# A change to a kernel

A Trainium2 kernel in raw Bass. Each change is traced through the code before it is run; then its result is given, and at the end why.

## The inputs

From the reference program:

~~~python
D_MODEL = 1024
BATCH = 1
SEQ = 256
DEPTH = 1
NSA_HEADS = 8
NSA_KV_HEADS = 2
NSA_HEAD_DIM = 64
CMP_BLOCK = 32
CMP_STRIDE = 16
CMP_HIDDEN = 256
SEL_BLOCK = 64
SEL_TOPK = 8
WINDOW = 512
Q_BLOCK = 64
FORCE_BONUS = 1e4
GLA_HEADS = 4
GLA_KEY_DIM = 64
GLA_VAL_DIM = 128
GLA_CHUNK = 64
GLA_GATE_RANK = 16
GLA_TAU = 16.0
ROPE_THETA = 500000.0
ROPE_DIM = NSA_HEAD_DIM // 4
N_EXPERTS = 32
TOP_K = 4
D_FF = 1024
SWIGLU_LIMIT = 7.0
SWIGLU_ALPHA = 1.702
EXPERT_BLOCK = 256
EPS = 1e-6
NEG_INF = -1e30
NSA_WIDTH = NSA_HEADS * NSA_HEAD_DIM
NSA_KV_WIDTH = NSA_KV_HEADS * NSA_HEAD_DIM
GLA_KEY_WIDTH = GLA_HEADS * GLA_KEY_DIM
GLA_WIDTH = GLA_HEADS * GLA_VAL_DIM
IN_SIZES = (NSA_WIDTH, NSA_KV_WIDTH, NSA_KV_WIDTH, NSA_KV_WIDTH, NSA_KV_WIDTH, NSA_KV_WIDTH, NSA_KV_WIDTH,
            NSA_HEADS * 3, GLA_KEY_WIDTH, GLA_KEY_WIDTH, GLA_WIDTH, GLA_GATE_RANK, GLA_WIDTH)
IN_WIDTH = sum(IN_SIZES)
kernel_name = 'hybrid_nsa_gla_moe_block'
~~~

The reference program's inputs, by name, type and shape:

~~~text
x: float32 [1, 256, 1024]
positions: int32 [1, 256]
norm1_g: float32 [1, 1024]
w_in: float32 [1, 1024, 2856]
nsa_q_norm_g: float32 [1, 64]
nsa_k_norm_g: float32 [1, 3, 64]
cmp_pos_k: float32 [1, 32, 64]
cmp_w1_k: float32 [1, 2048, 256]
cmp_w2_k: float32 [1, 256, 64]
cmp_pos_v: float32 [1, 32, 64]
cmp_w1_v: float32 [1, 2048, 256]
cmp_w2_v: float32 [1, 256, 64]
gla_w_gate: float32 [1, 16, 256]
gla_b_gate: float32 [1, 256]
gla_norm_g: float32 [1, 128]
w_out: float32 [1, 1024, 1024]
norm2_g: float32 [1, 1024]
w_router: float32 [1, 1024, 32]
b_router: float32 [1, 32]
w_gate_up: float32 [1, 32, 1024, 2048]
b_gate_up: float32 [1, 32, 2048]
w_down: float32 [1, 32, 1024, 1024]
b_down: float32 [1, 32, 1024]
~~~

## The kernel

This version passes the check below. Parts that the changes do not touch are left out, as marked.

~~~python
import math
import numpy as np
import concourse.bass as bass
from concourse import mybir
from contextlib import ExitStack
F32 = mybir.dt.float32
I32 = mybir.dt.int32
ALU = mybir.AluOpType
ACT = mybir.ActivationFunctionType
AX = mybir.AxisListType
P = 128
S, D = 256, 1024
NT = S // P
DK = D // P
DH = 64
HKV, G = 2, 4
HQ = HKV * G
NCMP, CST, CBL = 15, 16, 32
HID = 256
HKO = 32
NCW = HKO + NCMP
GH, DV, CH = 4, 128, 64
RANK = 16
GTAU = 16.0
E, TOPK, FF = 32, 4, 1024
CAP = 64
ROUNDS = S // CAP
EPS = 1e-6
NEG = -1e30
SCALE = DH ** -0.5
THETA, RD = 500000.0, 16
LIMIT, ALPHA = 7.0, 1.702
PROJ = [("w", 1024, 280), ("kv", 512, 512), ("q", 0, 512), ("gqk", 1304, 512), ("gv", 1816, 512), ("gr", 2344, 512)]
GLR_AT = 2328
NP = len(PROJ)
NF = NP + 4
NSLOT = 6
NRING = 10
PAIRS = ((0, 1), (4, 5), (6, 7), (2, 3), (8, 9))
NPAIR = len(PAIRS)
NSTEP = 5
FIRST, LAST = 3, 4
GROUPS = [-(-(E * (r + 1) - FIRST - LAST) // NSTEP) for r in range(ROUNDS)]
NPOS = NSTEP * GROUPS[-1] + FIRST + LAST + 1
SLOTW = 512 * DK
PIECES = 3
USES = NSTEP * PIECES // NPAIR
# ... lines 48 to 55 stand in the diff
QUARTERS = [(0, 0), (1, 0), (0, 1), (1, 1)]
N_SMALL = 10
N_LATE = 7
N_CONST = 20
FILLER = -3e38
MAGIC = 12582912.0
TWO_PI = (6.28125, 0.0019340515136718750, 2 * math.pi - 6.28125 - 0.0019340515136718750)
PI32 = 3.1415925
RSQRT_SEED = 1597463007.0
def heads_of(u):
    return HQ if UNITS[u][1] == 0 else HQ // 2
def exps_to(u):
    return sum(heads_of(n) for n in range(u + 1))
def decoder_layer(nc, x, positions, norm1_g, w_in, nsa_q_norm_g, nsa_k_norm_g, cmp_pos_k, cmp_w1_k, cmp_w2_k,
                  cmp_pos_v, cmp_w1_v, cmp_w2_v, gla_w_gate, gla_b_gate, gla_norm_g, w_out, norm2_g,
                  w_router, b_router, w_gate_up, b_gate_up, w_down, b_down, out):
    ctx = ExitStack()
    with ctx:
        place = [(nc.sbuf_base + 31) // 32 * 32]
        def at(name, shape, dt, offset):
            return nc.alloc_sbuf_tensor_at(name, shape, dt, offset=offset)
        def sb(name, shape, dt=F32):
            words = int(np.prod(shape[1:]))
            t = at(name, shape, dt, place[0])
            place[0] += (words * 4 + 31) // 32 * 32
            return t
        stage_at = place[0]
        stage = [sb(f"stage{i}", [P, SLOTW]) for i in range(NSLOT)]
        ident = sb("ident", [P, P])
        ones = sb("ones", [P, P])
        iota_i = sb("iota_i", [P, CAP], I32)
        iota_f = sb("iota_f", [P, CAP])
        posm = sb("posm", [P, NT, NPOS])
        gates4 = sb("gates4", [P, NT, NPOS])
        bias_t = sb("bias_t", [P, 2 * FF // P, E])
        rounds_f = sb("rounds_f", [P, 4])
        rounds_i = sb("rounds_i", [P, 1], I32)
        gt2 = sb("gt2", [P, 2 * DK])
        rs_y = sb("rs_y", [P, NT])
        xr = sb("xr", [P, NT, D])
        bdn = sb("bdn", [P, 512])
        gtt = sb("gtt", [P, S])
        extra = sb("extra", [P, SLOTW])
        spare = [place[0] + 4 * SLOTW * i for i in range(NRING - NSLOT - 1)]
        stage += [at(f"stage{NSLOT + i}", [P, SLOTW], F32, o) for i, o in enumerate(spare)]
        spare_end = place[0] + 4 * SLOTW * len(spare)
        eb = sb("eb", [P, NT, 256])
        en = sb("en", [P, NT, 256])
        es = sb("es", [P, NT, 256])
        loga = sb("loga", [P, NT, 256])
        kst = sb("kst", [P, 2, S])
        hid = sb("hid", [P, HID])
        hidt = sb("hidt", [P, 2, CH + NCW])
        qrt = sb("qrt", [P, G, S])
        assert place[0] <= spare[1]
        place[0] = spare[1]
        xt = sb("xt", [P, DK, S])
        qt = sb("qt", [P, G, S])
        sta = sb("sta", [P, 2, 3, DV])
        assert place[0] <= spare[2]
        place[0] = spare[2]
        pb_at = place[0]
        pb = sb("pb", [P, 2, HKV, 512])
        pt = sb("pt", [P, HKV, 512])
        kv = sb("kv", [P, NT, 512])
        assert place[0] <= spare_end
        place[0] = spare_end
        a_at = place[0]
        qdt = sb("qdt", [P, 2, S])
        kdt = sb("kdt", [P, 2, S])
        ats = sb("ats", [P, 2, NT, 2, P])
        b_at = place[0]
        gv = sb("gv", [P, NT, 512])
        gr = sb("gr", [P, NT, 512])
        stage.append(at(f"stage{NRING - 1}", [P, SLOTW], F32, a_at))
        assert place[0] == a_at + 4 * SLOTW
        slot_at = [stage_at + 4 * SLOTW * i for i in range(NSLOT)] + spare + [a_at]
        assert all(slot_at[b] == slot_at[a] + 4 * SLOTW for a, b in PAIRS)
        pairs = [at(f"pair{q}", [P, 2 * SLOTW], F32, slot_at[a]) for q, (a, b) in enumerate(PAIRS)]
        wrt = sb("wrt", [P, DK, E])
# ... lines 136 to 146 left out
        actf = sb("actf", [P, 4, 2, CAP])
        ys = sb("ys", [P, 512])
        onehot = sb("onehot", [P, NT, CAP])
        pgr = sb("pgr", [P, NT, 2, CAP])
        pgw = sb("pgw", [P, NT, 2, CAP])
        pgt = sb("pgt", [P, S])
        assert place[0] <= nc.sbuf_usable_end
        place[0] = shared
        rr = sb("rr", [P, NT, 12, DH])
        g12 = sb("g12", [P, 12, DH])
        vecs = sb("vecs", [1, 4 * DH + DV + E])
        gt = sb("gt", [P, NT, 24 + RANK])
        grows = sb("grows", [DK, P])
        grows2 = sb("grows2", [UP_PIECES, UP_K * P])
        glag = sb("glag", [P, DV])
        wgate = sb("wgate", [RANK + 1, 256])
        glrt = sb("glrt", [RANK + 1, S])
        w2 = sb("w2", [P, 2, 2, DH])
        cmask = sb("cmask", [P, 256])
        mc01 = sb("mc01", [P, NT, NCMP])
        mcneg = sb("mcneg", [P, NT, NCMP])
        tri = sb("tri", [P, P])
        after = sb("after", [P, P])
        blk2 = sb("blk2", [P, 2])
        gk0 = sb("gk0", [NCW, DH])
        kcn = sb("kcn", [NCW, DH])
        kcq = sb("kcq", [NCW, DH])
        vcs = sb("vcs", [NCW, DH])
        poss = sb("poss", [P, NT], I32)
        invf = sb("invf", [P, RD // 2])
        rope = sb("rope", [P, 5, NT, RD // 2])
        rtmp = sb("rtmp", [P, 4, 12, RD // 2])
        posl = sb("posl", [16, 2, P])
        post = sb("post", [P, 2, 16])
        kct = sb("kct", [P, NCMP])
        dect = sb("dect", [P, 2, 4])
        assert place[0] <= nc.sbuf_usable_end, (place[0], nc.sbuf_usable_end)
        junk = at("junk", [P, D], F32, pb_at)
        brow = at("brow", [E, 2 * FF], F32, pb_at)
        sq = at("sq", [P, 12, DH], F32, pb_at)
        tb = at("tb", [P, 2, 16, NCW], F32, a_at)
        kx = at("kx", [P, 2, HKV, P], F32, a_at + 6016)
        pcs = at("pcs", [P, NT, G, DH], F32, pb_at)
        sgr = at("sgr", [P, NT, 512], F32, shared)
        ot = at("ot", [P, DK, S], F32, a_at)
        gsq = at("gsq", [P, 2, 512], F32, shared + 4096)
        x1t = at("x1t", [P, DK, S], F32, b_at)
        sqx = gsq
        go = at("go", [P, NT, 512], F32, b_at)
        yout = at("yout", [P, NT, D], F32, yout_at)
        qd, kd, kstate = eb, en, es
        banks = [ctx.enter_context(nc.psum_tensor(f"bank{i}", [P, 512], F32)) for i in range(8)]
        up_banks, down_bank, x_bank = banks[4:6], banks[6], banks[7]
        st_used = [0]
        def stc(*shape):
            n = int(np.prod(shape))
            v = st[:, st_used[0]:st_used[0] + n]
            st_used[0] += n
            if len(shape) == 2:
                v = v.rearrange("p (a b) -> p a b", b=shape[1])
            if len(shape) == 3:
                v = v.rearrange("p (a b c) -> p a b c", b=shape[1], c=shape[2])
            return v
        ms_x, rs_x, nw_x, rq_x = stc(NT), stc(NT), stc(NT), stc(NT)
        ms_r, rs_r, nw_r = stc(NT, 12), stc(NT, 12), stc(NT, 12)
        ms_k, rs_k, nw_k = stc(1), stc(1), stc(1)
        ms_g, rs_g, nw_g = stc(NT, GH), stc(NT, GH), stc(NT, GH)
        ms_y, sd_y, nw_y, half_y = stc(NT), stc(NT), stc(NT), stc(NT)
        ms2 = stc(NT, 2)
        gsig = stc(NT, 24)
        cmax, cden = stc(NT, HQ), stc(NT, HQ)
        smax, sden, scoef = stc(len(UNITS), HQ), stc(len(UNITS), HQ), stc(len(UNITS), HQ)
        lg, lgm = stc(NT, E + TOPK), stc(NT, E + TOPK)
        top, msk, gate, lgr = stc(NT, 8), stc(NT, E), stc(NT, E), stc(NT, E)
        gsum, ntop = stc(NT), stc(NT)
        s = {n: ctx.enter_context(nc.semaphore("s_" + n)) for n in (
            "xin0 xin1 w_low grows1 grows g1_full g1t xt_full xt ms_x rsx proj_full proj small const act dve rope sin "
            "late rows_full gains glrw glrt_full glrt bias decay_full absz loga bexp dec qd qdt_full qdt at_full ats "
            "u_full sta sgr grg o_full gsq glaout kx_full kx post_full post tb h_full sigh hid ht_full hidt "
            "kc_full kcn kct_full kct gsg rn qt_full qt qr_ready qr_full qrt "
# ... lines 227 to 233 stand in the diff
            return w.rearrange("(k p) n -> p k n", p=P)
        def front_slot(i):
            width = 280 + RANK if i == 0 else 512
            return stage[i % NSLOT][:, 0:DK * width].rearrange("p (k n) -> p k n", k=DK)
        def comp_slot(i):
            return stage[i % NSLOT][:, 0:16 * HID].rearrange("p (k n) -> p k n", k=16)
        def front_arrived(eng, i):
            eng.wait_ge(s[f"stage{i % NSLOT}"], 16 * (i // NSLOT + 1))
        def front_loads(i):
            return len(range(i, NF, NSLOT)) if i < NSLOT else 0
        def piece(n, j):
            return j if n == 0 else PIECES * n - 1 + j
        def landed(eng, c, g=None):
            n = 16 * (c // NPAIR + 1)
# ... lines 248 to 254 stand in the diff
            eng.wait_ge(s[f"used{c % NPAIR}"], n if g is None else g * USES + n)
        def up_rows(q):
            return pairs[q].rearrange("p (k n) -> p k n", k=UP_K)
        def down_rows_of(q):
            return pairs[q].rearrange("p (k n) -> p k n", k=DN_K)
        def bc(ap, n):
            return ap.unsqueeze(len(ap.shape)).to_broadcast(list(ap.shape) + [n])
        w_up_v = w_gate_up[0].rearrange("e (j p i) n -> p e j (i n)", p=P, i=UP_K)
        w_dn_v = w_down[0].rearrange("e (p i) n -> p e (i n)", i=DN_K)
        def features(ti, k):
            j, i = k // UP_K, k % UP_K
            return xr[:, ti, UP_K * P * j:UP_K * P * (j + 1)].rearrange("p (q i) -> p i q", i=UP_K)[:, i, :]
        def source(e, j):
            return w_up_v[:, e, j, :] if j < UP_PIECES else w_dn_v[:, e, :]
        def half_columns(rows, half):
            return rows.rearrange("p (k b n) -> p k b n", b=2, n=512)[:, :, :, S * half:S * (half + 1)]
        def front_used(eng, i):
            if i < NP:
                eng.wait_ge(s["proj_full"], NT * (i + 1))
            elif i < NP + 2:
                eng.wait_ge(s["h_full"], i - NP + 1)
            else:
                eng.wait_ge(s["wo_full"], i - NP + 1)
        block = ctx.enter_context(nc.Block())
        @block.sync
        def _(sp):
            for ti in range(NT):
                sp.dma_start(xr[:, ti, :], x[0, ti * P:(ti + 1) * P, :]).then_inc(s[f"xin{ti}"], 16)
            w_in_v = split_k(w_in[0])
            for i in range(NF):
                if i >= NSLOT:
                    front_used(sp, i - NSLOT)
                if i < NP:
                    name, c0, width = PROJ[i]
                    src, dst = w_in_v[:, :, c0:c0 + width], front_slot(i)[:, :, 0:width]
                elif i < NP + 2:
                    src = split_k((cmp_w1_k, cmp_w1_v)[i - NP][0])
                    dst = comp_slot(i)
                else:
                    m = i - NP - 2
                    src, dst = split_k(w_out[0])[:, :, 512 * m:512 * (m + 1)], front_slot(i)
                if i == 0:
                    sp.dma_start(dst[:, 0:4, :], src[:, 0:4, :]).then_inc(s["w_low"], 16)
# ... lines 298 to 304 stand in the diff
            front_used(sp, NP)
            rows_in_place(0, 0, 0, 0, 2, "stage0")
            front_used(sp, NP + 1)
            rows_in_place(0, 0, 0, 2, 4, "ring0")
            front_used(sp, 4)
            rows_in_place(1, 0, 1, 0, 2, "stage4")
            sp.wait_ge(s["u_full"], 1)
            rows_in_place(2, 1, 0, 0, 2, "stage6")
            front_used(sp, 5)
            rows_in_place(1, 0, 1, 2, 4, "ring1")
            sp.wait_ge(s["o_full"], 1)
            rows_in_place(2, 1, 0, 2, 4, "ring2")
            sp.wait_ge(s["oc_half"], 3)
            rows_in_place(4, 0, 2, 0, 2, "down0")
            sp.wait_ge(s["wo_low"], 1)
            rows_in_place(3, 1, 1, 0, 1, "stage2")
            sp.wait_ge(s["wo_low"], 2)
            rows_in_place(3, 1, 1, 2, 3, "stage3")
            front_used(sp, NP + 2)
            rows_in_place(3, 1, 1, 1, 2, "stage2")
# ... lines 325 to 331 stand in the diff
            sp.wait_ge(s["used0"], 1)
            rows_in_place(0, 2, 0, 3, 4, "ring0")
            sp.wait_ge(s["rows_used"], 4)
# ... lines 335 to 351 stand in the diff
            sp.wait_ge(s["used0"], 2)
            rows_in_place(0, 2, 2, 3, 4, "ring0")
            sp.wait_ge(s["rows_used"], 13)
# ... lines 355 to 363 stand in the diff
                sp.wait_ge(s[f"used{c % NPAIR}"], g * USES + c // NPAIR)
            def expert_of(c):
                return (c + 1) // PIECES - (1 if (c + 1) % PIECES == UP_PIECES else 0)
            def fetch(c, g, expert):
                free(c, g)
                sp.dma_start(pairs[c % NPAIR][:], source(expert, (c + 1) % PIECES)).then_inc(s[f"ring{c % NPAIR}"], 16)
            first = 2 * NPAIR + PIECES
            with sp.Fori(0, groups) as g:
                experts = {d: sp.snap((g * NSTEP + d) % E, min_val=0, max_val=E - 1)
                           for d in sorted({expert_of(c) for c in range(first, first + NSTEP * PIECES)})}
                for c in range(first, first + NSTEP * PIECES):
                    fetch(c, g, experts[expert_of(c)])
            last = piece(FIRST + LAST - 1, 0)
            experts = {d: sp.snap((groups * NSTEP + d) % E, min_val=0, max_val=E - 1)
                       for d in range(expert_of(first), FIRST + LAST)}
            for c in range(first, last):
                fetch(c, groups, experts[expert_of(c)])
            this = experts[FIRST + LAST - 1]
            for j in range(UP_PIECES):
                free(last + j, groups)
                q = (last + j) % NPAIR
                rows_in_place(q, this, j, 0, 2, f"part{j}")
                rows_in_place(q, this, j, 2, 4, f"ring{q}")
            free(last + 2, groups)
            q = (last + 2) % NPAIR
            rows_in_place(q, experts[FIRST + LAST - 2], 2, 0, 2, "part2")
            rows_in_place(q, experts[FIRST + LAST - 2], 2, 2, 4, f"ring{q}")
            free(last + 3, groups)
            q = (last + 3) % NPAIR
            rows_in_place(q, this, 2, 0, 2, "part3")
            for half in range(2):
                sp.dma_start(half_columns(pairs[q][:, SLOTW:], half), half_columns(source(this, 2)[:, SLOTW:], half))\
                    .then_inc(s[f"tail{half + 1}"], 16)
            for half in range(2):
                for ti in range(NT):
                    sp.wait_ge(s["yout"], half * NT + ti + 1)
                    sp.wait_ge(s["yout_act"], half * NT + ti + 1)
                    sp.dma_start(out[0, ti * P:(ti + 1) * P, :].rearrange("p (b n) -> p b n", b=2)[:, :, S * half:S * (half + 1)],
                                 yout[:, ti, :].rearrange("p (b n) -> p b n", b=2)[:, :, S * half:S * (half + 1)])\
                        .then_inc(s["out"], 16)
            sp.wait_ge(s["out"], 16 * 2 * NT)
        @block.gpsimd
        def _(pool):
            c = [0]
            def step(ins):
                c[0] += 1
                ins.then_inc(s["const"], 1)
                pool.wait_ge(s["const"], c[0])
            def select(t, compare_op, fill, base, pattern, mult):
                step(nc.gpsimd.affine_select(out=t, in_=t, compare_op=compare_op, fill=fill, base=base,
                                             pattern=pattern, channel_multiplier=mult))
            step(nc.gpsimd.memset(ident[:], 0.0))
            select(ident[:], ALU.not_equal, 1.0, 0, [[-1, P]], 1)
            pool.dma_start(grows2[:], norm2_g[0].rearrange("(j q) -> j q", j=UP_PIECES)).then_inc(s["grows"], 16)
            step(nc.gpsimd.memset(glrt[:], 1.0))
            step(nc.gpsimd.memset(ones[:], 1.0))
            small = [
                (wgate[0:RANK, :], gla_w_gate[0]),
                (wgate[RANK:RANK + 1, :], gla_b_gate[0:1, :]),
                (poss[:], positions[0].rearrange("(t p) -> p t", p=P)),
                (vecs[:, 0:DH], nsa_q_norm_g[0:1, :]),
                (vecs[:, DH:4 * DH], nsa_k_norm_g.rearrange("o b d -> o (b d)")),
                (vecs[:, 4 * DH:4 * DH + DV], gla_norm_g[0:1, :]),
                (vecs[:, 4 * DH + DV:], b_router[0:1, :]),
                (brow[:], b_gate_up[0]),
                (posl[:, 0, :], cmp_pos_k[0].rearrange("(c i) d -> c (i d)", i=2)),
                (posl[:, 1, :], cmp_pos_v[0].rearrange("(c i) d -> c (i d)", i=2)),
            ]
            late = [
                (w2[:, 0, :, :], split_k(cmp_w2_k[0])),
                (w2[:, 1, :, :], split_k(cmp_w2_v[0])),
                (wrt[:].rearrange("p (j i) e -> p j (i e)", i=UP_K), w_router[0].rearrange("(j p i) e -> p j (i e)", p=P, i=UP_K)),
            ] + [(bdn[r * E:(r + 1) * E, :], b_down[0][:, 512 * (r % 2):512 * (r % 2) + 512]) for r in range(4)]
            assert len(small) == N_SMALL and len(late) == N_LATE
            pool.wait_ge(s["stage0"], 16)
            pool.wait_ge(s["ms_x"], 2)
            for dst, src in small:
                pool.dma_start(dst, src, allow_slow_non_contiguous=True).then_inc(s["small"], 16)
            for dst, src in late:
                pool.dma_start(dst, src, allow_slow_non_contiguous=True).then_inc(s["late"], 16)
# ... lines 444 to 461 left out
        def _(act):
# ... lines 463 to 617 left out
            def root(ti):
                act.wait_ge(s["sd"], 2 * ti + 1)
                nc.scalar.activation(sd_y[:, ti:ti + 1], ms2[:, ti, 1:2], ACT.Sqrt, scale=1.0 / D,
# ... lines 621 to 645 left out
            def glu_out(c, g=None):
                consumed(act, c, g)
                nc.scalar.copy(gu[:, 0, :].rearrange("p (i q) -> p q i", i=FQ),
                               up_banks[0][:].rearrange("p (q i) -> p q i", i=FQ)).then_inc(s["gu_hi"], 1)
# ... lines 650 to 697 left out
        def _(dve):
# ... lines 699 to 751 left out
            link(V.tensor_scalar(ms_x, ms_x, 1.0 / D, EPS, ALU.mult, ALU.add))
# ... lines 753 to 977 left out
            def half_square(ti):
                dve.wait_ge(s["sqy"], 2 * ti + 1)
                V.tensor_scalar(half_y[:, ti:ti + 1], ms2[:, ti, 0:1], 1.0 / D, EPS, ALU.mult, ALU.add).then_inc(s["sd"], 1)
            def root(ti):
# ... lines 982 to 984 left out
                link(V.scalar_tensor_tensor(out=ms_y[:, c], in0=ms2[:, ti, 1:2], scalar=1.0 / D, in1=half_y[:, c],
# ... lines 986 to 1041 left out
            def lin_out(c, g=None):
                consumed(dve, c, g)
                V.tensor_copy(gu[:, 1, :].rearrange("p (i q) -> p q i", i=FQ),
                              up_banks[1][:].rearrange("p (q i) -> p q i", i=FQ)).then_inc(s["gu_lo"], 1)
# ... lines 1046 to 1100 left out
            for half in range(2):
                cols = slice(S * half, S * (half + 1))
                for ti in range(NT):
                    dve.wait_ge(s["comb"], last_step * NT + (half * NT + ti + 1))
                    V.tensor_copy(yout[:, ti, 512:D][:, cols], banks[2 * ti + 1][:, cols]).then_inc(s["yout"], 1)
        @block.tensor
        def _(pe):
# ... lines 1108 to 1121 left out
            def project(n, part=None):
                name, c0, width = PROJ[n // NT]
                piece, ti = n // NT, n % NT
                if part != 1:
# ... lines 1126 to 1134 left out
                for k in range(DK) if part is None else range(4 * part, 4 * part + 4):
                    last = mm(banks[PROJ_BANKS[n]][:, 0:width], xt[:, k, ti * P:(ti + 1) * P],
                              front_slot(piece)[:, k, 0:width], start=k == 0, stop=k == DK - 1)
                if part != 0:
# ... lines 1139 to 1217 left out
            for k in range(2 * FF // P):
                rows = brow[:].rearrange("e (a q b i) -> e a b i q", a=2, b=2, i=FQ)[:, k // 8, k // FQ % 2, k % FQ, :]
# ... lines 1220 to 1400 left out
            def project_out(q, first, end):
# ... lines 1402 to 1409 left out
                elif q >= 2 and first == 0:
                    last.then_inc(s["wo_low"], 1)
# ... lines 1412 to 1485 left out
            def up_row(j, kk, w):
                k = UP_K * j + kk
                for a in range(2):
                    cols = w[:, kk, FF * a:FF * (a + 1)].rearrange("p (q b i) -> p b q i", b=2, i=FQ)
                    for b in range(2):
                        last = mm(up_banks[a][b * CAP:(b + 1) * CAP, :].rearrange("p (q i) -> p q i", i=FQ), xs[:, k, :],
                                  cols[:, b], start=k == 0, stop=k == DK - 1)
                return last
            def up_piece(j, c):
                w = up_rows(c % NPAIR)
                for kk in range(UP_K):
                    last = up_row(j, kk, w)
                last.then_inc(s[f"used{c % NPAIR}"], 1)
            def down_row(kk, row):
                for b in range(2):
                    last = mm(down_bank[b * CAP:(b + 1) * CAP, :], actf[:, kk % FQ, kk // FQ, :],
                              row[:, 512 * b:512 * (b + 1)], start=kk == 0, stop=kk == DN_K - 1)
                return last
            def slots(n):
                pe.wait_ge(s["pgw"], n + 1)
                for ti in range(NT):
                    last = tp(x_bank[:, ti * P:(ti + 1) * P], pgw[:, ti].rearrange("p a n -> p (a n)"), ident[:])
                last.then_inc(s["slots"], 1)
            def turn(n):
                for a, told in ((0, "gu_hi"), (1, "gu_lo")):
                    pe.wait_ge(s[told], n + 1)
                    for c in range(4):
                        last = tp(up_banks[a][:, c * P:(c + 1) * P], gu[:, a, c * P:(c + 1) * P], ident[:])
                    last.then_inc(s["up_t"], 1)
            def combine(n):
                pe.wait_ge(s["ys"], n + 1)
                pe.wait_ge(s["pgt"], n + 1)
                for ti in range(NT):
                    for m in range(2):
                        last = mm(banks[2 * ti + m][:], pgt[m * CAP:(m + 1) * CAP, ti * P:(ti + 1) * P],
                                  ys[m * CAP:(m + 1) * CAP, :], start=False, stop=True, skip_group_check=True)
                    last.then_inc(s["comb"], 1)
            keep_rows(4, 6)
            pe.wait_ge(s["x1t"], 4)
            for half, b in enumerate((x_bank, banks[6])):
                for ti in range(NT):
                    pe.wait_ge(s["onehot" if ti else "oh_first"], 1)
                    for m in range(2):
                        cols = xr[:, ti, 512 * m:512 * (m + 1)].rearrange("p (q h i) -> p h q i", h=2, i=2)[:, half]
                        last = mm(b[m * CAP:(m + 1) * CAP, 0:256].rearrange("p (q i) -> p q i", i=2), onehot[:, ti, :],
                                  cols, start=ti == 0, stop=ti == NT - 1)
                last.then_inc(s["xfill"], 1)
            for half, b in enumerate((x_bank, banks[6])):
                pe.wait_ge(s["xg_first"], half + 1)
                cols = xg[:, 256 * half:256 * (half + 1)].rearrange("p (q i) -> p i q", i=2)
                for c in range(2):
                    last = tp(b[:, c * P:(c + 1) * P], cols[:, c, :], ident[:])
                last.then_inc(s["xt_first"], 1)
            pe.wait_ge(s["xs_first"], 1)
            pe.wait_ge(s["stage0"], 16 * (front_loads(0) + 1))
            up_row(0, 0, up_rows(0)).then_inc(s["rows_used"], 1)
            up_row(0, 1, up_rows(0)).then_inc(s["rows_used"], 1)
            pe.wait_ge(s["xs"], 1)
            landed(pe, 0)
            up_row(0, 2, up_rows(0)).then_inc(s["rows_used"], 1)
            up_row(0, 3, up_rows(0)).then_inc(s["used0"], 1)
            pe.wait_ge(s["stage4"], 16 * (front_loads(4) + 1))
            up_row(1, 0, up_rows(1))
            up_row(1, 1, up_rows(1)).then_inc(s["rows_used"], 1)
            landed(pe, 1)
            up_row(1, 2, up_rows(1))
            up_row(1, 3, up_rows(1)).then_inc(s["used1"], 1)
            pe.wait_ge(s["xs"], 1)
            gather(1)
            turn(0)
            gather_turned(1)
            pe.wait_ge(s["gates4"], 1)
            pe.wait_ge(s["cnt_full"], 1)
            pe.wait_ge(s["rounds"], 1)
            for ti in range(NT):
                last = tp(banks[6][:, ti * P:(ti + 1) * P], gates4[:, ti, 0:ROUNDS * E], ident[:])
            last.then_inc(s["gt_full"], 1)
            keep_rows(6, 8)
            pe.wait_ge(s["xs"], 2)
            pe.wait_ge(s["lin_in"], 1)
            pe.wait_ge(s["stage6"], 16)
            up_row(0, 0, up_rows(2)).then_inc(s["rows_used"], 1)
            up_row(0, 1, up_rows(2)).then_inc(s["rows_used"], 1)
            landed(pe, 2)
            up_row(0, 2, up_rows(2)).then_inc(s["rows_used"], 1)
            up_row(0, 3, up_rows(2)).then_inc(s["used2"], 1)
            pe.wait_ge(s["stage2"], 16 * (front_loads(2) + 2))
            up_row(1, 0, up_rows(3))
            up_row(1, 1, up_rows(3)).then_inc(s["rows_used"], 1)
            pe.wait_ge(s["stage3"], 16 * (front_loads(3) + 1))
            landed(pe, 3)
            up_row(1, 2, up_rows(3))
# ... lines 1578 to 1589 stand in the diff
                turn(it)
                pe.wait_ge(s["xs"], it + 2)
                slots(it - 1)
                combine(it - 1)
            between(1)
            groups = pe.value_load(rounds_i[0:1, 0:1], min_val=GROUPS[0], max_val=GROUPS[-1])
            def up(n, it, g):
                pe.wait_ge(s["xs"], it + 1)
                pe.wait_ge(s["lin_in"], it)
                for j in range(UP_PIECES):
                    arrived(pe, piece(n, j), g)
                    up_piece(j, piece(n, j))
            def down(n, it, g):
                c = piece(n, UP_PIECES)
                pe.wait_ge(s["actf"], it)
                arrived(pe, c, g)
                for kk in range(DN_K):
                    last = down_row(kk, down_rows_of(c % NPAIR)[:, kk, :])
                last.then_inc(s[f"used{c % NPAIR}"], 1)
# ... lines 1609 to 1619 stand in the diff
            up_row(1, 3, up_rows(1)).then_inc(s["used1"], 1)
# ... lines 1621 to 1631 stand in the diff
                up(n, it, g)
                gather(it + 1)
                down(n, it, g)
                between(it)
            with pe.Fori(0, groups) as g:
                for r in range(NSTEP):
                    step(FIRST + r, g * NSTEP + (FIRST + r), g)
            pe.wait_ge(s["gtt"], 1)
            pe.wait_ge(s["late"], 16 * N_LATE)
            gated_bias()
            for r in range(LAST - 1):
                step(FIRST + r, groups * NSTEP + (FIRST + r), groups)
            n = FIRST + LAST - 1
            last_step = groups * NSTEP + n
            pe.wait_ge(s["xs"], last_step + 1)
            pe.wait_ge(s["lin_in"], last_step)
            for j in range(UP_PIECES):
                c = piece(n, j)
                pe.wait_ge(s[f"part{j}"], 16 * (ALL_PARTS[j] + 1))
                up_row(j, 0, up_rows(c % NPAIR))
                up_row(j, 1, up_rows(c % NPAIR))
                arrived(pe, c, groups)
                up_row(j, 2, up_rows(c % NPAIR))
                up_row(j, 3, up_rows(c % NPAIR)).then_inc(s[f"used{c % NPAIR}"], 1)
            slots(last_step - 1)
            turn(last_step)
            c = piece(n, 2)
            pe.wait_ge(s["actf"], last_step)
            pe.wait_ge(s["part2"], 16 * (ALL_PARTS[2] + 1))
            for kk in range(FQ):
                down_row(kk, down_rows_of(c % NPAIR)[:, kk, :])
            arrived(pe, c, groups)
            for kk in range(FQ, DN_K):
                last = down_row(kk, down_rows_of(c % NPAIR)[:, kk, :])
            last.then_inc(s[f"used{c % NPAIR}"], 1)
            pe.wait_ge(s["pgt"], last_step)
            slots(last_step)
            pe.wait_ge(s["actf"], last_step + 1)
            def last_down(half, j):
                w = half_columns(pairs[(c + 1) % NPAIR], half)
                for i in range(FQ):
                    kk = FQ * j + i
                    for b in range(2):
                        last = mm(up_banks[half][b * CAP:(b + 1) * CAP, 0:S], sig[:, i, j, :], w[:, kk, b, :],
                                  start=kk == 0, stop=kk == DN_K - 1)
                return last
            def combine_last(half):
                pe.wait_ge(s["ys"], last_step + (half + 1))
                pe.wait_ge(s["pgt"], last_step + 1)
                cols = slice(S * half, S * (half + 1))
                for ti in range(NT):
                    if half:
                        pe.wait_ge(s["yout_act"], ti + 1)
                        pe.wait_ge(s["yout"], ti + 1)
                    for m in range(2):
                        last = mm(banks[2 * ti + m][:, cols], pgt[m * CAP:(m + 1) * CAP, ti * P:(ti + 1) * P],
                                  ys[m * CAP:(m + 1) * CAP, cols], start=False, stop=True, skip_group_check=True)
                    last.then_inc(s["comb"], 1)
            pe.wait_ge(s["part3"], 16 * (ALL_PARTS[3] + 1))
            last_down(0, 0)
            combine(last_step - 1)
            last_down(1, 0)
            pe.wait_ge(s["tail1"], 16)
            last_down(0, 1).then_inc(s["down_last"], 1)
            combine_last(0)
            pe.wait_ge(s["tail2"], 16)
            last_down(1, 1).then_inc(s["down_last"], 1)
            combine_last(1)
def kernel(x, positions, norm1_g, w_in, nsa_q_norm_g, nsa_k_norm_g, cmp_pos_k, cmp_w1_k, cmp_w2_k,
           cmp_pos_v, cmp_w1_v, cmp_w2_v, gla_w_gate, gla_b_gate, gla_norm_g, w_out, norm2_g,
           w_router, b_router, w_gate_up, b_gate_up, w_down, b_down):
    import concourse.bacc as bacc
    from concourse.bass_utils import run_bass_kernel_spmd
    inputs = {
        "x": x, "positions": positions, "norm1_g": norm1_g, "w_in": w_in, "nsa_q_norm_g": nsa_q_norm_g,
        "nsa_k_norm_g": nsa_k_norm_g, "cmp_pos_k": cmp_pos_k, "cmp_w1_k": cmp_w1_k, "cmp_w2_k": cmp_w2_k,
        "cmp_pos_v": cmp_pos_v, "cmp_w1_v": cmp_w1_v, "cmp_w2_v": cmp_w2_v, "gla_w_gate": gla_w_gate,
        "gla_b_gate": gla_b_gate, "gla_norm_g": gla_norm_g, "w_out": w_out, "norm2_g": norm2_g,
        "w_router": w_router, "b_router": b_router, "w_gate_up": w_gate_up, "b_gate_up": b_gate_up,
        "w_down": w_down, "b_down": b_down,
# ... lines 1712 to 1715 left out
    y = nc.dram_tensor("y", (1, S, D), F32, kind="ExternalOutput").ap()
# ... lines 1717 to 1719 left out
~~~

## The check

Each version is built for the chip and then run in the instruction-level simulator with its race detector on. The run must end, and the outputs must be finite and agree with the reference within bounds. A version can fail by a data race, a semaphore race, a deadlock, NaN or inf, wrong values, a read of memory that it has not written, or a refusal by the build. The simulator fills memory that was never written with NaN and refuses most reads of bytes that still belong to an earlier tile. The race detector takes semaphore waits and drains, with what follows from them, as order. Queue order serves between TensorE's matmuls and transposes, except in the row-tile case below; on another engine it does not order a compute instruction's write after an earlier compute instruction's read, whatever the distance. It also counts as data races, when nothing orders them, two engines on one PSUM bank and 32-partition quadrant, reads included; two matmuls from different row tiles of one tiling mode into one bank and quadrant; and two Pool instructions in which different Q7 cores both read or both write the same 16 partitions, the cores being counted from each operand's start partition. A wait on an engine's compute instruction covers its earlier compute instructions. Most reads of SBUF or PSUM bytes last written under another tensor's name are refused, padding included.

## Change 1, to the kernel above

~~~diff
--- before.py
+++ after.py
@@ -48,8 +48,9 @@
 UP_PIECES = 2
 UP_K, DN_K = DK // UP_PIECES, DK
 ROWW = 2 * FF
-PARTS = {5: (0, 3), 6: (1, 1), 7: (2, 3), 8: (3, 1), 10: (0, 6), 11: (1, 2), 12: (2, 4)}
-ALL_PARTS = (6, 2, 4, 1)
+PARTS = {5: ("part0", 3), 6: ("part1", 1), 7: ("stage6", 2), 8: ("part3", 1), 9: ("down0", 2), 10: ("part0", 6), 11: ("part1", 2),
+         12: ("part2", 2)}
+ALL_PARTS = (6, 2, 2, 1)
 FQ = DN_K // 2
 PROJ_BANKS = [4, 5, 6, 7, 4, 5, 6, 7, 6, 7, 6, 7]
 UNITS = [(0, 0, 0), (1, 0, 0), (0, 1, 0), (0, 1, 1), (1, 1, 0), (1, 1, 1)]
@@ -227,7 +228,7 @@
             "sc_full soft nmax pexp scaled pt_full pts pv_full cs_full csub cexp pc pct_full pct oc_half "
             "ot ot_late goT_full ot_gla wo_full x1 sqy sd x1t_full x1t rt_full msk ntop gexp gate gates4 pos_full cnt_full "
             "rounds gt_full gtt yout yout_act down_last out "
-            "stage0 stage1 stage2 stage3 stage4 stage5 stage6 down0 wo_low "
+            "stage0 stage1 stage2 stage3 stage4 stage5 stage6 down0 down1 wo_low "
             "ring0 ring1 ring2 ring3 ring4 part0 part1 part2 part3 rows_used used0 used1 used2 used3 used4 xfill oh_first xg_first xt_first xrows xturn xs_first xs oh gu_hi gu_lo up_t glu_in lin_in clamp lin_mul sigm "
             "actf onehot pgr pgw slots pgt ys comb tail1 tail2 ").split()}
         def split_k(w):
@@ -248,7 +249,7 @@
             eng.wait_ge(s[f"ring{c % NPAIR}"], n if g is None else g * (16 * USES) + n)
         def arrived(eng, c, g=None):
             if c in PARTS:
-                eng.wait_ge(s[f"part{PARTS[c][0]}"], 16 * PARTS[c][1])
+                eng.wait_ge(s[PARTS[c][0]], 16 * PARTS[c][1])
             landed(eng, c, g)
         def consumed(eng, c, g=None):
             n = c // NPAIR + 1
@@ -298,7 +299,7 @@
                     dst, src = dst[:, 4:DK, :], src[:, 4:DK, :]
                 sp.dma_start(dst, src).then_inc(s[f"stage{i % NSLOT}"], 16)
                 if i == NP + 2:
-                    sp.dma_start(extra[:], source(0, 2)[:, SLOTW:]).then_inc(s["down0"], 16)
+                    sp.dma_start(extra[:], source(1, 2)[:, SLOTW:]).then_inc(s["down1"], 16)
             def rows_in_place(q, e, j, first, end, told):
                 cols = slice(ROWW * first, ROWW * end)
                 sp.dma_start(pairs[q][:, cols], source(e, j)[:, cols]).then_inc(s[told], 16)
@@ -325,7 +326,7 @@
             front_used(sp, NP + 3)
             rows_in_place(3, 1, 1, 3, 4, "ring3")
             sp.wait_ge(s["rt_full"], NT)
-            rows_in_place(4, 3, 1, 2, 4, "ring4")
+            rows_in_place(4, 0, 2, 2, 4, "ring4")
             for i in range(3):
                 sp.wait_ge(s["rows_used"], i + 1)
                 rows_in_place(0, 2, 0, i, i + 1, "part0")
@@ -335,17 +336,22 @@
             rows_in_place(1, 2, 1, 0, 2, "part1")
             sp.wait_ge(s["used1"], 1)
             rows_in_place(1, 2, 1, 2, 4, "ring1")
-            for i in range(3):
-                sp.wait_ge(s["rows_used"], i + 5)
-                rows_in_place(2, 1, 2, i, i + 1, "part2")
+            sp.wait_ge(s["rows_used"], 5)
+            rows_in_place(2, 1, 2, 0, 1, "stage6")
+            sp.wait_ge(s["rows_used"], 6)
+            rows_in_place(2, 1, 2, 1, 2, "ring2")
+            sp.wait_ge(s["rows_used"], 7)
+            rows_in_place(2, 4, 1, 2, 3, "part2")
             sp.wait_ge(s["used2"], 1)
-            rows_in_place(2, 1, 2, 3, 4, "ring2")
+            rows_in_place(2, 4, 1, 3, 4, "part2")
             sp.wait_ge(s["rows_used"], 8)
             rows_in_place(3, 3, 0, 0, 2, "part3")
             sp.wait_ge(s["used3"], 1)
             rows_in_place(3, 3, 0, 2, 4, "ring3")
             sp.wait_ge(s["rows_used"], 9)
-            rows_in_place(4, 3, 1, 0, 2, "ring4")
+            rows_in_place(4, 3, 1, 0, 2, "down0")
+            sp.wait_ge(s["used4"], 1)
+            rows_in_place(4, 3, 1, 2, 4, "ring4")
             for i in range(3):
                 sp.wait_ge(s["rows_used"], i + 10)
                 rows_in_place(0, 2, 2, i, i + 1, "part0")
@@ -355,9 +361,8 @@
             rows_in_place(1, 4, 0, 0, 2, "part1")
             sp.wait_ge(s["used1"], 2)
             rows_in_place(1, 4, 0, 2, 4, "ring1")
-            for i in range(2):
-                sp.wait_ge(s["rows_used" if i == 0 else "used2"], 14 if i == 0 else 2)
-                rows_in_place(2, 4, 1, 2 * i, 2 * i + 2, "ring2" if i else "part2")
+            sp.wait_ge(s["rows_used"], 14)
+            rows_in_place(2, 4, 1, 0, 2, "ring2")
             sp.wait_ge(s["rounds"], 1)
             groups = sp.value_load(rounds_i[0:1, 0:1], min_val=GROUPS[0], max_val=GROUPS[-1])
             def free(c, g):
@@ -1578,12 +1583,12 @@
             up_row(1, 3, up_rows(3)).then_inc(s["used3"], 1)
             gather(2)
             pe.wait_ge(s["actf"], 1)
-            pe.wait_ge(s["down0"], 32)
-            for kk in range(FQ):
+            pe.wait_ge(s["down0"], 16)
+            landed(pe, 4)
+            for kk in range(DN_K):
                 last = down_row(kk, down_rows_of(4)[:, kk, :])
-            last.then_inc(s["rows_used"], 1)
-            for kk in range(FQ, DN_K):
-                last = down_row(kk, extra[:, D * (kk - FQ):D * (kk - FQ + 1)])
+                if kk == FQ - 1:
+                    last.then_inc(s["rows_used"], 1)
             last.then_inc(s["used4"], 1)
             def between(it):
                 gather_turned(it + 1)
@@ -1609,11 +1614,11 @@
             pe.wait_ge(s["xs"], 3)
             pe.wait_ge(s["lin_in"], 2)
             landed(pe, 5)
-            pe.wait_ge(s["part0"], 16 * PARTS[5][1])
+            pe.wait_ge(s[PARTS[5][0]], 16 * PARTS[5][1])
             for kk in range(UP_K):
                 up_row(0, kk, up_rows(0)).then_inc(s["rows_used" if kk < UP_K - 1 else "used0"], 1)
             landed(pe, 6)
-            pe.wait_ge(s["part1"], 16 * PARTS[6][1])
+            pe.wait_ge(s[PARTS[6][0]], 16 * PARTS[6][1])
             up_row(1, 0, up_rows(1))
             up_row(1, 1, up_rows(1)).then_inc(s["rows_used"], 1)
             up_row(1, 2, up_rows(1))
@@ -1621,11 +1626,13 @@
             gather(3)
             pe.wait_ge(s["actf"], 2)
             landed(pe, 7)
-            pe.wait_ge(s["part2"], 16 * PARTS[7][1])
-            for kk in range(DN_K):
+            pe.wait_ge(s[PARTS[7][0]], 16 * PARTS[7][1])
+            for kk in range(FQ):
                 last = down_row(kk, down_rows_of(2)[:, kk, :])
-                if kk == FQ - 1:
-                    last.then_inc(s["rows_used"], 1)
+            last.then_inc(s["rows_used"], 1)
+            pe.wait_ge(s["down1"], 16)
+            for kk in range(FQ, DN_K):
+                last = down_row(kk, extra[:, D * (kk - FQ):D * (kk - FQ + 1)])
             last.then_inc(s["used2"], 1)
             between(2)
             def step(n, it, g):
~~~

### Trace

1. The diff, hunk by hunk.
 - `PARTS`/`ALL_PARTS`: the entries of `PARTS` become (semaphore name, count). Chunk 7 moves to stage6 count 2, chunk 9 gains down0 count 2, chunk 12 becomes part2 count 2. `ALL_PARTS[2]` goes from 4 to 2.
 - Semaphore list: adds `down1`.
 - `arrived`: waits on the named semaphore.
 - SP, `i == NP + 2`: `extra` takes the second half of expert 1's down weights and increments down1.
 - SP after `rt_full`: pair 4 units 2-3 take expert 0's down weights, on ring4.
 - SP refills: pair 2 units 0 to 3 on stage6, ring2, part2, part2; pair 4 in two halves on down0 and ring4, the second after used4.
 - SP: the last early pair 2 load is units 0-1 on ring2 after rows_used 14.
 - PE chunk 4: all eight rows from pair 4.
 - PE chunks 5 and 6: renamed waits only.
 - PE chunk 7: rows 0-3 from pair 2, rows 4-7 from `extra`.

2. Chunk numbering. `piece(n, j)` gives chunks 0,1 for up of expert 0, 2,3 for up of expert 1, 4 for down 0, 5,6 for up 2, 7 for down 1, 8,9 for up 3, 10 for down 2, 11,12 for up 4. The pair is `c % 5`. Each pair has 8192 columns, so four units of `ROWW` = 2048. A down chunk has two 1024-column rows per unit. `first` is 2*5+3 = 13, so the regular fetches start at chunk 13.

3. Values of rows_used. Chunk 0 gives 1, 2, 3; chunk 1 gives 4; chunk 2 gives 5, 6, 7; chunk 3 gives 8; chunk 4 gives 9; chunk 5 gives 10, 11, 12; chunk 6 gives 13; chunk 7 gives 14. The edits keep one increment in chunk 4 (at `kk == FQ - 1`) and one in chunk 7, so the total is unchanged.

4. Chunk 4. Units 0-1 arrive by `rows_in_place(4, 0, 2, 0, 2, "down0")`, and units 2-3 by `rows_in_place(4, 0, 2, 2, 4, "ring4")`. PE waits down0 >= 16, and `landed(pe, 4)` waits ring4 >= 16. The source is expert 0's piece 2, which is its down matrix. Slot 9 is overwritten after `rt_full` reaches NT, at the same point and over the same bytes as before. The operand is a pair row, the same SBUF view as for rows 0-3. Data and counts agree.

5. Chunk 9. After rows_used 9 its first half goes to down0 (total 32); after used4 >= 1 its second half goes to ring4 (total 32). `arrived` asks down0 >= 32 and ring4 >= 16*(9//5+1) = 32. Could either refill mix with the first fill? PE passed both waits before row 0 of chunk 4, and rows_used 9 and used4 follow those matmuls. Both refills are therefore ordered after the waits they could disturb.

6. Deadlock through the new used4 wait on SP. PE reaches used4 after chunk 4, whose two loads stand earlier in SP's program. Chunk 5's loads (`part0` three times, `ring0`) also stand before it. No printed wait forms a cycle.

7. `extra`. SLOTW is 512*8 = 4096, so `source(1, 2)[:, SLOTW:]` holds down rows 4-7. PE reads `extra[:, D * (kk - FQ):...]` for kk 4-7 after down1 >= 16. It is written once under its own name and lies outside every pair. Rows 0-3 come from pair 2 units 0-1. The read is covered by the down1 wait.

8. Chunk 7 and chunk 12 totals. stage6 counts 16 from chunk 2 and 16 from chunk 7 unit 0; `PARTS[7]` asks 32. ring2 counts 16 from chunk 2, 16 from chunk 7 unit 1 and 16 from chunk 12 units 0-1; `landed` asks 16, 32 and 48 for chunks 2, 7 and 12. part2 gets two increments, 32, as `PARTS[12]` asks. The tail waits 16*(2+1) = 48, which its own load supplies. All totals match, so the remaining question is when each increment may arrive.

9. When may stage6's second increment arrive? SP waits rows_used >= 5, which PE's row 0 of chunk 2 raises after `pe.wait_ge(s["stage6"], 16)`. That wait has already passed on PE, so the order holds.

10. When may ring2's second increment arrive? SP has `sp.wait_ge(s["rows_used"], 6)` and then `rows_in_place(2, 1, 2, 1, 2, "ring2")`. On PE the order for chunk 2 is: wait stage6; `up_row(0, 0, ...)` raising rows_used to 5; `up_row(0, 1, ...)` raising it to 6; only then `landed(pe, 2)`, which is ring2 >= 16; then rows 2 and 3. The signal that releases the second DMA precedes the wait for the first DMA.

11. Is the first ring2 DMA ordered before the second some other way? It is `rows_in_place(2, 1, 0, 2, 4, "ring2")`, issued on SP after `o_full`. SP never waits on ring2 in the printed lines between the two. Rows 0 and 1 on PE depend on stage6, xs and lin_in, none of which shows that ring2's load has landed. Both DMAs sit on SP's queue, but the Trainium skill's DMA page says completion is not FIFO per issuing engine. It also warns that two DMAs in flight sharing one semaphore can let a wait pass early, since the later one's partial increments fill the count.

12. Worked numbers. Suppose the first load has posted 10 of its 16 and rows_used reaches 6. The second DMA is issued and may post 6 early. ring2 is then 16, `landed(pe, 2)` passes, and rows 2 and 3 read units 2-3 before all of them have landed. The ring2 >= 16 wait can therefore be met by different increments. The former code sent this unit to part2 and raised ring2 only after used2, which follows `landed(pe, 2)`; that separation is gone.

13. The remaining refills. Units 2 and 3 of pair 2 wait for rows_used 7 and used2, so chunk 2 has read them; chunk 7 no longer touches those units. Chunk 12 units 0-1 wait for rows_used 14, raised after chunk 7's rows 0-3 and after `landed(pe, 7)`, so ring2's third increment is ordered. `free` for chunk 14 asks used4 >= 2, which chunk 9 supplies. Some `between` and step lines are left out, but they come after chunk 2 in PE's program and cannot order the two ring2 loads.

14. Weighing. Layout, data selection and totals hold, and no cycle appears. The fault is the second ring2 increment, unordered with PE's ring2 >= 16 wait of chunk 2. A slow first load could also give stale reads of units 2-3, but the ambiguous count is the primary fault and exists without unlucky timing. The forecast is a semaphore race on ring2.

Verdict before the run: it fails with a semaphore race (chance of passing: 8 in 100).

### Result

The version failed with a semaphore race.

~~~text
SemaphoreRace: SP (I-214) increments semaphore 216:s_ring2 from 16 to 32 and is not ordered after PE (I-2876)'s wait for it >= 16, which can be met by SP (I-186) (incremented it to 16) and also by this update: on hardware the wait may pass after either.
~~~

## Trying a fix

Step 10 found it: SP's I-214 is the `rows_used` 6 load, I-186 chunk 2's second half, and PE's I-2876 is `landed(pe, 2)`, ring2 >= 16. The second ring2 increment must follow `used2`; stage6's chunk 2 wait already precedes row 1, so stage6 can carry unit 1.

~~~diff
--- before.py
+++ after.py
@@ -49,7 +49,7 @@
 UP_K, DN_K = DK // UP_PIECES, DK
 ROWW = 2 * FF
-PARTS = {5: ("part0", 3), 6: ("part1", 1), 7: ("stage6", 2), 8: ("part3", 1), 9: ("down0", 2), 10: ("part0", 6), 11: ("part1", 2),
-         12: ("part2", 2)}
-ALL_PARTS = (6, 2, 2, 1)
+PARTS = {5: ("part0", 3), 6: ("part1", 1), 7: ("stage6", 3), 8: ("part3", 1), 9: ("down0", 2), 10: ("part0", 6), 11: ("part1", 2),
+         12: ("part2", 1)}
+ALL_PARTS = (6, 2, 1, 1)
 FQ = DN_K // 2
 PROJ_BANKS = [4, 5, 6, 7, 4, 5, 6, 7, 6, 7, 6, 7]
@@ -340,9 +340,9 @@
             rows_in_place(2, 1, 2, 0, 1, "stage6")
             sp.wait_ge(s["rows_used"], 6)
-            rows_in_place(2, 1, 2, 1, 2, "ring2")
+            rows_in_place(2, 1, 2, 1, 2, "stage6")
             sp.wait_ge(s["rows_used"], 7)
             rows_in_place(2, 4, 1, 2, 3, "part2")
             sp.wait_ge(s["used2"], 1)
-            rows_in_place(2, 4, 1, 3, 4, "part2")
+            rows_in_place(2, 4, 1, 3, 4, "ring2")
             sp.wait_ge(s["rows_used"], 8)
             rows_in_place(3, 3, 0, 0, 2, "part3")
~~~

Chunk 7 waits stage6 >= 48 for both units. ring2 reaches 32 only after `used2`, which follows chunk 2's wait, and 48 only after `rows_used` 14, which follows chunk 7's wait. Chunk 12 asks part2 >= 16 and ring2 >= 48; the tail asks part2 >= 32. Chunk 7 now also waits for chunk 12's unit 3, but `used2` precedes it, so no cycle appears. The risk is a fault in left-out lines. Chance of passing: 91 in 100.

The patched version passed the check.

The check found no race, deadlock or wrong value in the patched version, which was not run on a chip. "The second ring2 increment must follow `used2`" is too strong: rows_used 7 also follows `landed(pe, 2)`. The patch cures the race but over-orders. The kept `landed(pe, 7)` makes chunk 7 await chunk 12's unit 3, which it does not read.

## Why change 1 failed

An increment that a wait for at least a count did not count is safe if ordered after the wait, or after the increments the wait counted; here it was neither. The ground is the Trainium skill's DMA page, as step 11 cites it. Before the change, `used2` >= 1 stood between the two ring2 loads. A chip could be harmed too: rows 2 and 3 might read units 2-3 before they land (not run).

The trace in hindsight. Step 10 decided it; step 11 ruled out another printed order, and step 12 gave the harm.

Recounted and correct: rows_used 1 to 14 (step 3), down0 32 and ring4 32 (step 5), stage6 32, ring2 48, part2 32 and the tail's 48 in the failing version (step 8). The patched version has stage6 48, ring2 48, part2 16 and the tail's 32.

Steps 6 and 13 rested partly on left-out lines. Step 13 is wrong about which: `between` and `step` are printed in full, counting the diff, and what is left out is the body of helpers that they call, such as `gather` and `gather_turned`. Its conclusion stands for the calls made in `between` and `step`, since those come after chunk 2's wait on PE. The patched version keeps the `used4` wait, the `extra` swap and the chunk 4 and 9 halves, and it passed, so the check found no fault there. Step 14's stale read belongs to the same race and needs the same timing.

To carry over. When a DMA refill is moved to a semaphore that an earlier load also raises, and the consumer's wait for that load does not count the refill, check that the signal releasing the refill comes after that wait, or after that load has landed, not merely after part of the consumer's work.
